# A change to a kernel

A Trainium2 kernel in raw Bass. Each change is traced through the code before it is run; then its result is given, and at the end why.

## The inputs

From the reference program:

~~~python
D_MODEL = 1024
BATCH = 1
SEQ = 256
DEPTH = 1
RET_HEADS = 4
RET_QK_DIM = 128
RET_V_DIM = 256
RET_CHUNK = 128
RET_QK_W = RET_HEADS * RET_QK_DIM
RET_V_W = RET_HEADS * RET_V_DIM
NA_HEADS = 8
NA_HEAD_DIM = 64
NA_W = NA_HEADS * NA_HEAD_DIM
GRID_W = 64
NA_WIN_ROWS = 8
NA_WIN_COLS = 16
NA_Q_BLOCK_COLS = 16
NA_K_BLOCK_COLS = 32
NA_REL_ROWS = 2 * NA_WIN_ROWS - 1
NA_REL_COLS = 2 * NA_WIN_COLS - 1
D_FF = 2816
RMS_EPS = 1e-6
ROPE_BASE = 10000.0
NEG_INF = -1e30
MIX_SPLITS = (RET_QK_W, RET_QK_W, RET_V_W, RET_V_W, NA_W, NA_W, NA_W, D_MODEL, D_MODEL)
MIX_IN_W = sum(MIX_SPLITS)
DEPTH_2 = 2
N_MIXERS = 2
N_A = (DEPTH_2 + 1) // 2
N_B = DEPTH_2 // 2
WIDTH = 3 * D_MODEL // 2
LRU_HEADS = 12
LRU_BLOCK = WIDTH // LRU_HEADS
CONV_A = 4
CONV_B = 3
LRU_C = 8.0
NORM_EPS = 1e-6
_drawn_inputs = setup_inputs
def setup_inputs(seed=0):
    out = dict(first_inputs(seed))
    for name, value in second_inputs(seed + 1).items():
        if name != "x":
            out[name + "_2"] = value
    return out
def setup_inputs(seed=0):
    import zlib
    import numpy as np
    out = dict(_drawn_inputs(seed))
    spreads = {}
    factors = {'na_rel_bias': 8.0,
     'ffn2_post_norm': 3.031,
     'norm_g_2': 3.491,
     'a_conv_b_2': 3.123,
     'a_gate_b_2': 8.0,
     'final_g_2': 2.836}
    for name, (base, spread) in spreads.items():
        noise = np.random.default_rng([zlib.crc32(name.encode()), seed]).standard_normal(out[name].shape)
        drawn = base * np.exp(spread * noise) if base else spread * noise
        out[name] = __import__('jax').numpy.asarray(drawn.astype(out[name].dtype))
    for name, factor in factors.items():
        out[name] = (out[name] * factor).astype(out[name].dtype)
    return out
~~~

## The kernel

This version passes the check below. Parts that the changes do not touch are left out, as marked.

~~~python
from contextlib import ExitStack
import numpy as np
import concourse.bass as bass
from concourse import mybir
F32 = mybir.dt.float32
F32R = mybir.dt.float32r
ALU = mybir.AluOpType
ACT = mybir.ActivationFunctionType
P = 128
S = 256
T = S // P
DM = 1024
KD = DM // P
FF = 2816
W2 = 1536
CH = W2 // P
RH, RQ, RV = 4, 128, 256
NH, ND = 8, 64
GW, GR = 64, S // 64
WIN = 16
QB, KB = 16, 32
NB = GW // QB
# ... lines 23 to 28 stand in the diff
UNIT = 512
GROUP = 4 * UNIT
RING = 6
STAGES = [("f1_in", 22), ("f1_out", 11), ("mix_in", 26), ("na_out", 2), ("ret_out", 4), ("mix_out", 4),
          ("f2_in", 22), ("f2_out", 11), ("a_in", 12), ("a_out", 6), ("b_in", 24), ("b_out", 6)]
# ... lines 34 to 46 stand in the diff
SPLIT_COUNTS = [("t0", 4), ("f1_in", 2), ("t1", 4), ("yret", 4), ("merged", 4), ("t2", 4),
                ("f2_in", 2), ("t3", 4), ("gate", 6), ("t4", 4), ("b_in", 12)]
FIRST_SPLIT = {name: sum(n for _, n in SPLIT_COUNTS[:i]) for i, (name, _) in enumerate(SPLIT_COUNTS)}
STRAIGHT, CHUNKS = 4, 18
CHUNKS_BEFORE = {"f1_in": 0, "f2_in": CHUNKS}
A_STRAIGHT, A_PAIRS = 4, 8
B_STRAIGHT, B_PAIRS = 4, 20
RELEASE = []
for _name, _n in STAGES:
    for _g in range(_n):
        if _name in CHUNKS_BEFORE and _g >= STRAIGHT:
            RELEASE.append(("chunk", CHUNKS_BEFORE[_name] + _g - STRAIGHT + 1))
        elif _name == "a_in" and _g >= A_STRAIGHT:
# ... lines 60 to 65 stand in the diff
            else:
                RELEASE.append(("acc", FIRST_ACC[_name] + (_g // 2 if _name.endswith("_in") else 0) + 1))
        else:
            RELEASE.append(("used", 1 + sum(kind == "used" for kind, _ in RELEASE)))
NORMS = [(0, False, 0.0, None), (1, True, 0.5, "f1_out"), (2, True, 1.0, "mix_out"), (3, True, 0.5, "f2_out"),
         (4, False, 1.0, "a_out"), (5, False, 1.0, "b_out")]
NEXT_GROUP = [FIRST_GROUP[name] for name in ("f1_in", "mix_in", "f2_in", "a_in", "b_in")] + [NG]
# ... lines 73 to 79 left out
def build(nc, weights, x_in, gains, ident_in, rot_in, colmask_in, dist_in, decay_in, lam_in, bias_in, gate_w_in,
          gate_b_in, conv_a_in, conv_ab_in, conv_b_in, out):
    with ExitStack() as ctx:
        base = nc.sbuf_base + (-nc.sbuf_base) % 32
        cursor = [base]
        def at(name, shape, dt, offset):
            return nc.alloc_sbuf_tensor_at(name, shape, dt, offset=offset)
# ... lines 87 to 92 left out
        def sem(name):
            return ctx.enter_context(nc.semaphore(name))
        w_lo = at("w_lo", [P, RING, GROUP], F32R, cursor[0])
        raw = sb("raw", [P, RING, GROUP])
        w_hi = sb("w_hi", [P, RING, GROUP], F32R)
        xT = sb("xT", [P, KD, 2, S], F32R)
# ... lines 99 to 103 left out
        ident, gain0 = ident_gain[:, 0:P], ident_gain[:, P:P + KD]
# ... lines 105 to 130 left out
        area = cursor[0] + (base - cursor[0]) % 1024
# ... lines 132 to 145 left out
        nqT = at("nqT", [P, UNITS, P], F32, area)
        nkT = at("nkT", [P, NH // 2, S], F32, area + 8192)
        nv = at("nv", [P, T, NH * ND], F32, area + 12288)
        yretT_hi = at("yretT_hi", [P, KD, S], F32R, area)
        yretT_lo = at("yretT_lo", [P, KD, S], F32R, area + 24576)
        rqT = at("rqT", [P, RH, S], F32, area + 16384)
        rkT = at("rkT", [P, RH, S], F32, area + 20480)
        m_ret = at("m_ret", [P, T, DM], F32, area + 16384)
        rv = at("rv", [P, T, RH * RV], F32, area + 24576)
        ynaT_hi = at("ynaT_hi", [P, NH // 2, S], F32R, area + 12288)
# ... lines 156 to 161 stand in the diff
        stage = at("stage", [P, T, 512], F32, area + 53248)
        rot_b = at("rot_b", [P, T, 512], F32, area + 57344)
        dist = at("dist", [P, 2, T, S], F32, temp_at + 4096)
        bias_raw = at("bias_raw", [P, 2, GR, KB], F32, area + 61440)
        bias_m = at("bias_m", [P, 2, GR, KB], F32, area + 62464)
# ... lines 167 to 186 left out
        acc = ctx.enter_context(nc.psum_tensor("acc", [P, T, 2, UNIT], F32))
        aux = ctx.enter_context(nc.psum_tensor("aux", [P, 4, UNIT], F32))
        landed = [sem(f"landed{i}") for i in range(RING)]
# ... lines 190 to 196 left out
        lo_done = sem("lo_done")
        group_used = sem("group_used")
        acc_full = [sem(f"acc_full{t}") for t in range(T)]
        acc_free_act = [sem(f"acc_free_act{t}") for t in range(T)]
        acc_free_dve = [sem(f"acc_free_dve{t}") for t in range(T)]
# ... lines 202 to 212 left out
        bank_full = sem("bank_full")
        bank_hi = sem("bank_hi")
        bank_free = sem("bank_free")
# ... lines 216 to 235 left out
        pad_set = sem("pad_set")
        rot_done = sem("rot_done")
        s_full = sem("s_full")
        s_reduced = sem("s_reduced")
        p_ready = sem("p_ready")
        pT_full = sem("pT_full")
# ... lines 242 to 247 stand in the diff
        ret_sq = sem("ret_sq")
        ret_std_s = sem("ret_std_s")
        y_ret_ready = sem("y_ret_ready")
        ret_acc_full = sem("ret_acc_full")
# ... lines 252 to 258 left out
        pair_full = sem("pair_full")
# ... lines 260 to 265 left out
        b_half_full = sem("b_half_full")
# ... lines 267 to 280 left out
        def wait_acc_free(pe, t, n):
            a = ACC_ORDER[:n].count("A")
            v = n - a
            if a:
                pe.wait_ge(acc_free_act[t], a)
            if v:
                pe.wait_ge(acc_free_dve[t], v)
        def act_frees(t, instruction):
            instruction.then_inc(acc_free_act[t], 1)
        def pair_bank(b):
            return acc[:, b % 4 // 2, b % 2]
        block = ctx.enter_context(nc.Block())
        @block.sync
        def _(sp):
            def load_x(t, h):
                part = slice(h * DM // 2, (h + 1) * DM // 2)
# ... lines 297 to 303 stand in the diff
                        sp.dma_start(nv_b[b][r * KB:(r + 1) * KB, :], nv[first:first + KB, r // 2, :])\
                            .then_inc(nv_spread, 16)
            sp.dma_start(ident_gain[:], ident_in).then_inc(ident_landed, 16)
            load_x(0, 0)
            sp.dma_start(raw[:, 0, 0:GROUP // 2], weights[0][:, 0:GROUP // 2]).then_inc(half_landed, 16)
            load_x(1, 0)
            sp.dma_start(raw[:, 0, GROUP // 2:], weights[0][:, GROUP // 2:]).then_inc(landed[0], 16)
            load_x(0, 1)
            load_x(1, 1)
            for g in range(1, RING):
# ... lines 314 to 323 stand in the diff
                part = slice(h * DM // 2, (h + 1) * DM // 2)
                sp.dma_start(out[0:P, part], tmp[:, 0, part]).then_inc(stored, 16)
            sp.wait_ge(last_out_dve, 1)
            sp.dma_start(out[P:2 * P, DM // 2:], tmp[:, 1, DM // 2:]).then_inc(stored, 16)
            sp.wait_ge(stored, 16 * 2 * T)
        @block.gpsimd
        def _(pool):
# ... lines 331 to 340 left out
            for dst, src in ((colmask, colmask_in), (conv_a, conv_a_in), (conv_ab, conv_ab_in),
                             (conv_b, conv_b_in), (gate_b, gate_b_in), (rot, rot_in)):
                pool.dma_start(dst[:], src).then_inc(consts_in, 16)
# ... lines 344 to 355 left out
            pool.wait_ge(bank_full, FIRST_FILL["t1"] + 4)
            pool.dma_start(dist[:], dist_in).then_inc(dist_in_s, 16)
            g.memset(nqT[64:128, :, 0:64], 0.0).then_inc(pad_set, 1)
            pool.wait_ge(pad_set, 1)
            g.memset(nqT[0:64, :, 64:128], 0.0).then_inc(pad_set, 1)
            pool.wait_ge(pad_set, 2)
            def mask_bias(s):
                pool.wait_ge(bias_in_s[s % 2], 16 * (s // 2 + 1))
                if s == 0:
                    pool.wait_ge(consts_in, 16 * 8)
                if s >= 2:
                    pool.wait_ge(s_reduced, s - 1)
                g.tensor_tensor(bias_m[:, s % 2], bias_raw[:, s % 2],
                                colmask[:, KINDS[s % NB]].unsqueeze(1).to_broadcast([P, GR, KB]), ALU.add).then_inc(bias_ready, 1)
                if s + 2 < UNITS:
                    load_bias(s + 2)
            mask_bias(0)
# ... lines 373 to 379 stand in the diff
                mask_bias(s)
            pool.wait_ge(xn_ready, 12)
            load_gains(3, 5, 6)
            pool.wait_ge(x_ready, 2 * 2 + 1)
            pool.dma_start(gate_w[:], gate_w_in).then_inc(gate_w_in_s, 16)
            pool.wait_ge(xn_ready, 16)
            load_gains(4, None, 7)
            def input_gates(chunks):
                for ch in chunks:
                    pool.wait_ge(g_taken, ch + 1)
                    step(g.tensor_tensor(ri[:, ch, 1], ri[:, ch, 1], u[:, ch], ALU.mult))
                    g.tensor_tensor(ri[:, ch, 1], ri[:, ch, 1], u[:, ch], ALU.add).then_inc(iu_ready, 1)
# ... lines 392 to 395 left out
        def _(act):
# ... lines 397 to 399 left out
            def round_group(g):
                act.wait_ge(landed[g % RING], 16 * (g // RING + 1))
                a.activation(w_hi[:, g % RING], raw[:, g % RING], ACT.Copy).then_inc(hi_done, 1)
# ... lines 403 to 406 left out
            def take_hi(stage_name, n, dst, bank, source=None, scale=1.0):
                act.wait_ge(bank_full, FIRST_FILL[stage_name] + n + 1)
                a.activation(dst, source if source is not None else aux[:, bank], ACT.Copy, scale=scale)\
                    .then_inc(bank_hi, 1)
            def norm(n, post, factor, stage_name):
                def root(t, which):
                    c = which * 2 + t
                    scale = rstd0[:, t:t + 1] if n == 1 and which == 0 else 1.0
# ... lines 415 to 418 left out
                def first(t):
                    if post:
                        act.wait_ge(acc_full[t], FIRST_ACC[stage_name] + 1)
                        root(t, 0)
                def second(t):
                    if post:
                        act.wait_ge(x_ready, 2 * (n - 1) + t + 1)
                    else:
                        act.wait_ge(acc_free_dve[t], ACC_ORDER[:FIRST_ACC[stage_name] + 1].count("V"))
                    root(t, 1)
                def parts(t):
                    if n == 5:
                        return
                    for h in range(2):
                        take_hi(f"t{n}", 2 * t + h, xT_hi[:, 4 * h:4 * h + 4, t * P:(t + 1) * P], 2 * t + h,
                                source=aux[:, 2 * t + h].rearrange("p (c q) -> p c q", c=4))
# ... lines 435 to 486 left out
            def swiglu(which, normed):
                st = f"{which}_in"
                g0, c0, f0 = FIRST_GROUP[st], FIRST_ACC[st], FIRST_FILL[st]
# ... lines 490 to 501 left out
                def hidden_hi(j, par):
                    act.wait_ge(bank_full, f0 + 1 + j)
                    dst = hT_hi[:, bass.ds(2 * j, 2), :] if not isinstance(j, int) else hT_hi[:, 2 * j:2 * j + 2, :]
# ... lines 505 to 533 left out
                if g0 == 0:
                    act.wait_ge(rstd0_row_full, 1)
                    a.activation(rstd0_row[:], aux[:, 2, 0:S], ACT.Copy).then_inc(rstd0_row_ready, 1)
# ... lines 537 to 552 left out
            g0, c0 = FIRST_GROUP["mix_in"], FIRST_ACC["mix_in"]
            def exp_step(s):
                act.wait_ge(s_reduced, s + 1)
                if s >= 2:
                    act.wait_ge(pT_full, s - 1)
                a.activation(prob[:, s % 2], neg_s[:, s % 2], ACT.Exp, bias=neg_max[:, s:s + 1], scale=-1.0,
                             accum_out=prob_sum[:, s:s + 1]).then_inc(p_ready, 1)
            def pair_hi(p):
                act.wait_ge(o_full, NB * (p + 1))
                if p == 0:
                    act.wait_ge(nv_spread, 16 * NB * GR)
                for e in range(2):
                    i = a.activation(ynaT_hi[64 * e:64 * e + 64, p, :], aux[64 * e:64 * e + 64, 3, e * S:(e + 1) * S],
                                     ACT.Copy)
                i.then_inc(y_hi, 1)
            def ret_squares(h):
                act.wait_ge(bank_full, FIRST_FILL["rp"] + h + 1)
# ... lines 570 to 576 left out
                act.wait_ge(ret_sq, h + 1)
            for c in range(13):
                for t in range(T):
                    par = c % 2
                    slot = 2 * c + t
# ... lines 582 to 594 stand in the diff
                        i = a.activation(y_ret[:, t, (c - 7) * 512:(c - 6) * 512], source, ACT.Tanh, scale=0.5)
                        i.then_inc(gate_ready[t], 1)
                    elif c >= 9:
                        dst, col = (m_ret, c - 9) if c < 11 else (m_na, c - 11)
                        act_frees(t, a.activation(dst[:, t, col * 512:(col + 1) * 512], source, ACT.Tanh, scale=0.5))
                    if 3 <= slot < 3 + RH:
# ... lines 601 to 610 stand in the diff
                        a.activation(ret_std[:], ret_sumsq[:], ACT.Sqrt, bias=eps4[:], scale=4.0 / RV)\
                            .then_inc(ret_std_s, 1)
# ... lines 613 to 619 stand in the diff
            for t in range(T):
                for h in range(2):
                    take_hi("merged", 2 * t + h, xT_hi[:, 4 * h:4 * h + 4, t * P:(t + 1) * P], 2 * t + h,
                            source=aux[:, 2 * t + h].rearrange("p (c q) -> p c q", c=4), scale=0.5)
                if t == 0:
                    round_to(FIRST_GROUP["mix_out"] + 4)
# ... lines 626 to 629 left out
            g0, c0, f0 = FIRST_GROUP["a_in"], FIRST_ACC["a_in"], FIRST_FILL["a_in"]
            def conv_start(f):
                if f < A_STRAIGHT:
                    act.wait_ge(bank_full, f0 + f + 1)
                else:
                    act.wait_ge(pair_full, f - A_STRAIGHT + 1)
                source = aux[:, f % 2] if f < A_STRAIGHT else pair_bank(f - A_STRAIGHT)
                for k in range(2):
                    ch = 2 * f + k
                    a.activation(u[:, ch], source[:, k * S:(k + 1) * S], ACT.Identity,
                                 bias=conv_ab[:, ch:ch + 1], scale=conv_a[:, ch, 3:4]).then_inc(conv_head, 1)
            def gates_of(ch):
                act.wait_ge(g_full, ch + 1)
                for k in range(2):
                    i = a.activation(ri[:, ch, k], aux[:, 2 + ch % 2, k * S:(k + 1) * S],
                                     ACT.Tanh if k else ACT.Sigmoid, bias=gate_b[:, ch, k:k + 1],
                                     scale=0.5 if k else 1.0)
                    if k == 1:
                        i.then_inc(g_taken, 1)
            def exp_tanh(ch):
                act.wait_ge(g_taken, ch + 1)
                a.activation(av[:, ch], ri[:, ch, 0], ACT.Exp, scale=lrate[:, ch:ch + 1]).then_inc(et_ready, 1)
                a.activation(ri[:, ch, 0], ri[:, ch, 0], ACT.Tanh, scale=lrate_half[:, ch:ch + 1]).then_inc(et_ready, 1)
# ... lines 653 to 656 left out
            def root(m):
                act.wait_ge(et_ready, 8 * (m + 1))
                a.activation(ri[:, 4 * m:4 * m + 4, 0], ri[:, 4 * m:4 * m + 4, 0], ACT.Sqrt,
                             bias=zero[:], scale=-1.0).then_inc(mult_ready, 1)
            def stage_columns(c, t):
                act.wait_ge(acc_full[t], c0 + c + 1)
                act_frees(t, a.activation(a_stage[c][:, t], acc[:, t, c], ACT.Copy))
            def gate_tanh(p):
                act.wait_ge(pair_full, p + 3)
                a.activation(yg[p], pair_bank(p + 2), ACT.Tanh, scale=0.5).then_inc(gate_tanh_ready, 1)
# ... lines 667 to 723 left out
            g0, c0, f0 = FIRST_GROUP["b_in"], FIRST_ACC["b_in"], FIRST_FILL["b_in"]
# ... lines 725 to 730 left out
            def b_hi(j, par):
                act.wait_ge(b_y_ready, 1 + j)
                dst = yT_hi[:, j, :] if isinstance(j, int) else yT_hi[:, bass.ds(j, 1), :].rearrange("p a q -> p (a q)")
# ... lines 734 to 783 left out
        def _(dve):
# ... lines 785 to 975 left out
            g0, c0 = FIRST_GROUP["mix_in"], FIRST_ACC["mix_in"]
            def copy_fill(name, n, copies):
                dve.wait_ge(bank_full, FIRST_FILL[name] + n + 1)
                for k, (dst, src) in enumerate(copies):
                    i = v.tensor_copy(dst, src)
                i.then_inc(bank_free, 1)
            def heads_of(bank):
                return aux[:, bank].rearrange("p (c q) -> p c q", c=4)
            def rotate(t, par, n):
                source = acc[:, t, par].rearrange("p (h s i) -> p h s i", h=RH, s=2)
                turned = rot_b[:, t].rearrange("p (h s i) -> p h s i", h=RH, s=2)
                v.tensor_tensor(stage[:, t].rearrange("p (a i) -> p a i", a=2 * RH),
                                acc[:, t, par].rearrange("p (a i) -> p a i", a=2 * RH),
                                rot[:, t, 0:1].to_broadcast([P, 2 * RH, 64]), ALU.mult)
                v.tensor_tensor(turned[:, :, 0], source[:, :, 1], rot[:, t, 2:3].to_broadcast([P, RH, 64]), ALU.mult)
                i = v.tensor_tensor(turned[:, :, 1], source[:, :, 0], rot[:, t, 1:2].to_broadcast([P, RH, 64]),
                                    ALU.mult)
                i.then_inc(acc_free_dve[t], 1)
            for c in range(13):
                for t in range(T):
                    par, slot = c % 2, 2 * c + t
                    if 2 <= slot < 2 + RH:
                        dve.wait_ge(dist_in_s, 16)
                        for h in (slot - 2,):
                            step(v.tensor_scalar(decay[:, h], dist[:, 0], log_gamma[:, h:h + 1], None, ALU.mult))
                            v.scalar_tensor_tensor(decay[:, h].rearrange("p a q -> p (a q)"),
                                                   dist[:, 1].rearrange("p a q -> p (a q)"),
# ... lines 1003 to 1032 stand in the diff
                        v.scalar_tensor_tensor(part, part, 1.0, acc[:, t, par], ALU.add, ALU.mult)\
                            .then_inc(acc_free_dve[t], 1)
# ... lines 1035 to 1041 stand in the diff
                        h = slot - 12
                        dve.wait_ge(bank_full, FIRST_FILL["rs"] + h + 1)
                        if h == 0:
                            dve.wait_ge(decay_done, RH)
# ... lines 1046 to 1052 stand in the diff
                            dve.wait_ge(o_full, s - 2)
                        v.tensor_copy(probT[:, (s - 1) % 2], aux[:, 2, 0:P]).then_inc(pT_copied, 1)
                    if 0 <= s < UNITS:
                        dve.wait_ge(s_full, s + 1)
# ... lines 1057 to 1059 left out
                        v.tensor_tensor_reduce(out=neg_s[:, s % 2], in0=aux[:, 1, 0:P],
                                               in1=bias_m[:, s % 2].rearrange("p a q -> p (a q)"), scale=-1.0,
                                               scalar=3e38, op0=ALU.add, op1=ALU.min,
                                               accum_out=neg_max[:, s:s + 1]).then_inc(s_reduced, 1)
                    if 0 <= s - 2 < UNITS and (s - 2) % NB == NB - 1:
                        p = (s - 2) // NB
                        dve.wait_ge(y_hi, p + 1)
                        for e in range(2):
                            rows, cols = slice(64 * e, 64 * e + 64), slice(e * S, (e + 1) * S)
                            i = v.tensor_tensor(ynaT_lo[rows, p, :], aux[rows, 3, cols],
                                                ynaT_hi[rows, p, :].bitcast(F32), ALU.subtract)
                        i.then_inc(y_taken, 1)
                    if 18 <= slot < 22:
# ... lines 1073 to 1077 left out
                        i.then_inc(bank_free, 1)
                        if h == RH - 1:
                            dve.wait_ge(bank_free, FIRST_FILL["rp"] + RH)
                    if slot == 22:
                        dve.wait_ge(ret_std_s, 1)
                        step(v.reciprocal(ret_rstd[:], ret_std[:]))
                        for tt in range(T):
                            for h in range(RH):
                                part = y_ret[:, tt, h * RV:(h + 1) * RV]
                                i = v.tensor_scalar(part, part, ret_rstd[:, tt, h:h + 1], None, ALU.mult)
                            i.then_inc(y_ret_ready, 1)
                    if slot in (24, 25):
                        tt = slot - 24
                        cols = slice(tt * P, (tt + 1) * P)
# ... lines 1092 to 1098 stand in the diff
                dve.wait_ge(acc_free_act[t], ACC_ORDER[:FIRST_ACC["na_out"]].count("A"))
                v.scalar_tensor_tensor(m_na[:, t], m_na[:, t], 1.0, acc[:, t].rearrange("p h n -> p (h n)"),
                                       ALU.add, ALU.mult).then_inc(acc_free_dve[t], 1)
            for t in range(T):
                dve.wait_ge(acc_free_dve[t], ACC_ORDER[:FIRST_ACC["na_out"] + 1].count("V"))
                if t == 1:
                    low_to(FIRST_GROUP["mix_out"] + 2)
                dve.wait_ge(ret_acc_full, t + 1)
# ... lines 1107 to 1116 left out
                for h in range(2):
                    cols, chunks = slice(t * P, (t + 1) * P), slice(4 * h, 4 * h + 4)
                    take_lo("merged", 2 * t + h, xT_lo[:, chunks, cols], xT_hi[:, chunks, cols], heads_of(2 * t + h),
                            scale=0.5)
# ... lines 1121 to 1123 left out
            g0, c0, f0 = FIRST_GROUP["a_in"], FIRST_ACC["a_in"], FIRST_FILL["a_in"]
            def conv_rest(f):
                dve.wait_ge(conv_head, 2 * f + 2)
                source = aux[:, f % 2] if f < A_STRAIGHT else pair_bank(f - A_STRAIGHT)
# ... lines 1128 to 1134 left out
                i.then_inc(bank_free if f < A_STRAIGHT else pair_taken, 1)
# ... lines 1136 to 1211 left out
            g0, c0, f0, q0 = FIRST_GROUP["b_in"], FIRST_ACC["b_in"], FIRST_FILL["b_in"], FIRST_SPLIT["b_in"]
# ... lines 1213 to 1321 left out
        def _(pe):
# ... lines 1323 to 1469 left out
            def first_columns(n, st):
                run = norm_transposes(n)
                g0 = FIRST_GROUP[st]
                def operand(t):
                    return lambda half: wait_operand(FIRST_FILL[f"t{n}"] + 2 * t + half + 1)
                wait_acc_free(pe, 0, FIRST_ACC[st])
                column_tile(g0, 0, 0, operand(0))
                column_tile(g0 + 2, 1, 0, lambda half: run(1) if half else None)
                wait_acc_free(pe, 1, FIRST_ACC[st])
                column_tile(g0, 0, 1, operand(1))
                column_tile(g0 + 2, 1, 1)
            def swiglu(which, n):
                st = f"{which}_in"
                g0, c0, f0 = FIRST_GROUP[st], FIRST_ACC[st], FIRST_FILL[st]
# ... lines 1484 to 1486 left out
                def hidden_transposes(j, par):
                    for t in range(T):
                        pe.wait_ge(acc_free_dve[t], prods0 + 1 + j)
                    pe.wait_ge(bank_free, f0 if isinstance(j, int) and j < 2 else f0 - 1 + j)
# ... lines 1491 to 1494 left out
                    i.then_inc(bank_full, 1)
                c_before = CHUNKS_BEFORE[st]
                def chunk(c):
                    pe.wait_ge(lo_done, g0 + STRAIGHT + c + 1)
                    if c < 2:
                        pe.wait_ge(acc_free_dve[c], n_dve + 2)
# ... lines 1501 to 1503 left out
                    for half in range(2):
                        dst = acc[:, c % 2, half]
# ... lines 1506 to 1520 left out
                def wait_chunk(g):
                    if g < STRAIGHT // 2:
                        pe.wait_ge(bank_free, f0 + g + 1)
# ... lines 1524 to 1526 left out
                          lambda t: pe.wait_ge(up_summed, c_before + CHUNKS - 1 + t))
            swiglu("f1", 0)
            g0, c0 = FIRST_GROUP["mix_in"], FIRST_ACC["mix_in"]
            def transposes(bank, source, n_free):
                pe.wait_ge(bank_free, n_free)
# ... lines 1532 to 1549 stand in the diff
            def prob_transposes(s):
                pe.wait_ge(p_scaled, s + 1)
                if s:
                    pe.wait_ge(pT_copied, s)
                m.transpose(aux[:, 2, 0:P], prob[:, s % 2], ident[:]).then_inc(pT_full, 1)
            def attend(s):
                p, b = s // NB, s % NB
                pe.wait_ge(pT_copied, s + 1)
                if s == 0:
                    pe.wait_ge(nv_spread, 16 * NB * GR)
                elif b == 0:
                    pe.wait_ge(y_taken, p)
                tokens = aux[:, 3].rearrange("p (a c) -> p a c", c=GW)[:, :, b * QB:(b + 1) * QB]
# ... lines 1563 to 1579 stand in the diff
                    h = slot - 12
                    pe.wait_ge(bank_free, FIRST_FILL["rs"] + h)
                    for k in range(T):
                        i = m.matmul(aux[:, 0, k * S:(k + 1) * S], rkT[:, h, k * P:(k + 1) * P], rqT[:, h, :],
                                     start=True, stop=True)
                    i.then_inc(bank_full, 1)
                if 18 <= slot < 22:
                    h = slot - 18
                    pe.wait_ge(bank_free, FIRST_FILL["rp"] + h)
                    if h == 0:
                        for t in range(T):
                            pe.wait_ge(acc_free_act[t], ACC_ORDER[:c0 + 7].count("A"))
                    for t in range(T):
                        for k in range(T):
# ... lines 1594 to 1619 stand in the diff
                wait_acc_free(pe, t, FIRST_ACC["na_out"])
                if t == 0:
                    pe.wait_ge(y_taken, NH // 2)
                for n in range(2):
                    out_tile("na_out", n, t, ynaT_hi, ynaT_lo, NH // 2, acc_target, lambda t: (acc_full[t], 1))
            def aux_target(t, half):
                return aux[:, 2 * t + half]
            def merged_transposes(t):
                for h in range(2):
                    pe.wait_ge(merged_ready, 2 * t + h + 1)
                    bank = 2 * t + h
# ... lines 1631 to 1633 left out
                    i.then_inc(bank_full, 1)
            pe.wait_ge(bank_free, FIRST_FILL["yret"] + 4)
# ... lines 1636 to 1640 left out
            for t in range(T):
                wait_acc_free(pe, t, FIRST_ACC["mix_out"])
                for n in range(4):
                    pe.wait_ge(bank_free, FIRST_FILL["merged"] + 2 * t + n // 2 + 1)
                    out_tile("mix_out", n, t, xT_hi, xT_lo, KD, acc_target, lambda t: (acc_full[t], 1),
                             (lambda: norm_transposes(2)(0)) if t == 1 and n == 3 else None)
# ... lines 1647 to 1649 left out
            g0, c0, f0 = FIRST_GROUP["a_in"], FIRST_ACC["a_in"], FIRST_FILL["a_in"]
            n_act = ACC_ORDER[:c0].count("A")
            def staged_transposes(c):
                for t in range(T):
                    wait_acc_free(pe, t, c0 + c + 1)
                for f in (2 * c, 2 * c + 1):
                    pe.wait_ge(bank_free, f0 + max(0, f - 1))
# ... lines 1657 to 1661 left out
                    i.then_inc(bank_full, 1)
            def lru_gates(ch):
                if ch < 8:
                    pe.wait_ge(bank_free, f0 + ch // 2 + 1)
# ... lines 1666 to 1674 left out
            def pair_product(b, half):
                g = g0 + A_STRAIGHT + b
                if half == 0:
                    pe.wait_ge(lo_done, g + 1)
                    if b < 4:
                        pe.wait_ge(acc_free_act[b // 2], n_act + 1 + b % 2)
                    else:
                        pe.wait_ge(pair_taken, b - 3)
                dst, slot = pair_bank(b)[:, half * S:(half + 1) * S], g % RING
# ... lines 1684 to 1704 left out
            g0, c0, f0 = FIRST_GROUP["b_in"], FIRST_ACC["b_in"], FIRST_FILL["b_in"]
            n_dve = ACC_ORDER[:c0].count("V")
            def b_transposes(j, par):
                for t in range(T):
                    pe.wait_ge(acc_free_dve[t], n_dve + 1 + j)
                if isinstance(j, int) and j < 2:
                    pe.wait_ge(bank_free, f0)
# ... lines 1712 to 1717 left out
                i.then_inc(bank_full, 1)
            def b_pair(n):
                g = g0 + B_STRAIGHT + n
                pe.wait_ge(lo_done, g + 1)
                if n < 2:
                    pe.wait_ge(acc_free_dve[n], n_dve + 2)
                else:
                    pe.wait_ge(b_summed, n - 1)
                for half in range(2):
                    dst = acc[:, n % 2, half]
# ... lines 1728 to 1732 left out
                    i.then_inc(b_half_full, 1)
# ... lines 1734 to 1739 left out
            out_stage("b_out", yT_hi, yT_lo, CH, lambda n: pe.wait_ge(bank_free, f0 + 2 * n + 2),
                      free=lambda t: pe.wait_ge(b_summed, B_PAIRS - 1 + t))
def _stream(inputs):
    def columns(w, order):
        w = w.reshape(KD, P, -1)[:, :, order]
        w = w.reshape(2, 4, P, order.shape[0], UNIT).transpose(3, 0, 2, 1, 4)
        return w.reshape(-1, P, GROUP)
    def pairs(w, order):
        w = w.reshape(KD, P, -1)[:, :, order]
        return w.transpose(2, 1, 0, 3).reshape(-1, P, GROUP)
    def rows(w):
        return w.reshape(-1, 2, P, DM).transpose(0, 2, 1, 3).reshape(-1, P, GROUP)
    def blocks(parts, width, at):
        each = at[1] // width
        return np.array([[p * at[1] + b * width + i for p in parts for i in range(width)] for b in range(each)])
    ff = blocks((0, 1), 256, (0, FF))[:STRAIGHT // 2]
    ff_chunks = blocks((0, 1), P, (0, FF))[STRAIGHT:]
# ... lines 1757 to 1764 stand in the diff
    b_pairs = np.stack([blocks(parts, P, (0, W2)) for parts in ((1, 2), (3, 0))], axis=1)[B_STRAIGHT // 2:]
# ... lines 1766 to 1772 stand in the diff
def _bias_windows(rel):
    rows = rel[:, REL_R // 2 - (GR - 1):REL_R // 2 + GR]
    padded = np.pad(rows, ((0, 0), (0, 0), (GW - 1 - REL_C // 2, GW - 1 - REL_C // 2)))
    p, b, e, r, c, key_r, key_c = np.ix_(range(NH // 2), range(NB), range(2), range(GR), range(QB), range(GR), range(KB))
    windows = padded[2 * p + e, key_r - r + GR - 1, np.array(KEY0)[b] + key_c - (b * QB + c) + GW - 1]
    return windows.reshape(UNITS, P, GR, KB)
def _by_chunk(v):
    v = np.asarray(v)
    return np.moveaxis(v.reshape(v.shape[:-1] + (CH, P)), (-1, -2), (0, 1))
# ... lines 1782 to 1824 left out
~~~

## The check

Each version is built for the chip and then run in the instruction-level simulator with its race detector on. The run must end, and the outputs must be finite and agree with the reference within bounds. A version can fail by a data race, a semaphore race, a deadlock, NaN or inf, wrong values, a read of memory that it has not written, or a refusal by the build. The simulator fills memory that was never written with NaN and refuses most reads of bytes that still belong to an earlier tile. The race detector takes semaphore waits and drains, with what follows from them, as order. Queue order serves between TensorE's matmuls and transposes, except in the row-tile case below; on another engine it does not order a compute instruction's write after an earlier compute instruction's read, whatever the distance. It also counts as data races, when nothing orders them, two engines on one PSUM bank and 32-partition quadrant, reads included; two matmuls from different row tiles of one tiling mode into one bank and quadrant; and two Pool instructions in which different Q7 cores both read or both write the same 16 partitions, the cores being counted from each operand's start partition. A wait on an engine's compute instruction covers its earlier compute instructions. Most reads of SBUF or PSUM bytes last written under another tensor's name are refused, padding included.

## Change 1, to the kernel above

~~~diff
--- before.py
+++ after.py
@@ -23,6 +23,7 @@
 KEY0 = [min(max(b * QB - WIN // 2, 0), GW - KB) for b in range(NB)]
 KINDS = [0, 1, 1, 2]
 UNITS = NH // 2 * NB
+FIRST_UNIT = 7
 REL_R, REL_C = 15, 31
 EPS = 1e-6
 BIG = 1e30
@@ -34,13 +35,13 @@
 NG = sum(n for _, n in STAGES)
 FIRST_GROUP = {name: sum(n for _, n in STAGES[:i]) for i, (name, _) in enumerate(STAGES)}
 GROUPS = dict(STAGES)
-ACC_READERS = {"f1_in": "V" * 2, "f1_out": "V", "mix_in": "AAAVVAAVVAAAA", "na_out": "V", "mix_out": "V",
+ACC_READERS = {"f1_in": "V" * 2, "f1_out": "V", "mix_in": "AVVVVAAVVAAAA", "na_out": "V", "mix_out": "V",
                "f2_in": "V" * 2, "f2_out": "V", "a_in": "AA", "a_out": "V", "b_in": "V" * 2, "b_out": "V"}
 ACC_ORDER = "".join(ACC_READERS.values())
 FIRST_ACC = {}
 for _name in ACC_READERS:
     FIRST_ACC[_name] = sum(len(v) for k, v in ACC_READERS.items() if k in FIRST_ACC)
-FILL_COUNTS = [("t0", 4), ("f1_in", 2), ("t1", 4), ("nq", 2), ("nk", 2), ("rq", 2), ("rk", 2), ("rs", 4), ("rp", 4),
+FILL_COUNTS = [("t0", 4), ("f1_in", 2), ("t1", 4), ("rq", 2), ("rk", 2), ("rs", 4), ("rp", 4),
                ("yret", 4), ("merged", 4), ("t2", 4), ("f2_in", 2), ("t3", 4),
                ("a_in", 4), ("t4", 4), ("b_in", 12)]
 FIRST_FILL = {name: sum(n for _, n in FILL_COUNTS[:i]) for i, (name, _) in enumerate(FILL_COUNTS)}
@@ -60,6 +61,8 @@
             RELEASE.append(("pair", _g - A_STRAIGHT + 1))
         elif _name == "b_in" and _g >= B_STRAIGHT:
             RELEASE.append(("b_half", 2 * (_g - B_STRAIGHT + 1)))
+        elif _name == "mix_in" and _g in (4, 6):
+            RELEASE.append(("acc0", FIRST_ACC[_name] + _g // 2 + 1))
         elif _name.endswith("_in") and _g % 2 or _name.endswith("_out") and _g == _n - 1:
             if _name == "ret_out":
                 RELEASE.append(("ret", T))
@@ -156,6 +159,7 @@
         ynaT_lo = at("ynaT_lo", [P, NH // 2, S], F32R, temp_at + 4096)
         decay = at("decay", [P, RH, T, S], F32, area + 32768)
         m_na = at("m_na", [P, T, DM], F32, area + 32768)
+        nqk_part = at("nqk_part", [P, T, 2, S], F32, area + 40960)
         y_ret = at("y_ret", [P, T, RH * RV], F32, area + 40960)
         nv_b = [at(f"nv_b{b}", [P, NH * ND], F32, place)
                 for b, place in enumerate((area + 49152, area + 51200, area + 64512, temp_at + 2048))]
@@ -242,6 +246,7 @@
         pT_copied = sem("pT_copied")
         p_scaled = sem("p_scaled")
         nv_spread = sem("nv_spread")
+        nqk_copied = sem("nqk_copied")
         o_full = sem("o_full")
         y_hi = sem("y_hi")
         y_taken = sem("y_taken")
@@ -297,7 +302,7 @@
                 sp.dma_start(x[:, t, part], x_in[t * P:(t + 1) * P, part]).then_inc(x_landed[t][h], 16)
             def spread_nv():
                 for t in range(T):
-                    sp.wait_ge(acc_free_act[t], ACC_ORDER[:FIRST_ACC["mix_in"] + 3].count("A"))
+                    sp.wait_ge(acc_free_act[t], ACC_ORDER[:FIRST_ACC["mix_in"] + 1].count("A"))
                 for b in range(NB):
                     for r in range(GR):
                         first = r % 2 * GW + KEY0[b]
@@ -314,10 +319,10 @@
                 sp.dma_start(raw[:, g, :], weights[g]).then_inc(landed[g], 16)
             for g in range(RING, NG):
                 kind, n = RELEASE[g - RING]
-                sp.wait_ge({"used": group_used, "acc": acc_full[1], "ret": ret_acc_full, "pair": pair_full, "b_half": b_half_full,
+                sp.wait_ge({"used": group_used, "acc": acc_full[1], "acc0": acc_full[0], "ret": ret_acc_full, "pair": pair_full, "b_half": b_half_full,
                             "chunk": chunk_full}[kind], n)
                 sp.dma_start(raw[:, g % RING, :], weights[g]).then_inc(landed[g % RING], 16)
-                if g - RING == FIRST_GROUP["mix_in"] + 5:
+                if g - RING == FIRST_GROUP["mix_in"] + 1:
                     spread_nv()
             for h in range(2):
                 sp.wait_ge(xn_ready, 2 * 2 * 5 + h + 1)
@@ -373,7 +378,7 @@
             mask_bias(1)
             for n in range(2 * T):
                 t = n % T
-                pool.wait_ge(acc_free_dve[t], ACC_ORDER[:FIRST_ACC["mix_in"] + 4 + n // T].count("V"))
+                pool.wait_ge(acc_free_dve[t], ACC_ORDER[:FIRST_ACC["mix_in"] + (2, 5)[n // T]].count("V"))
                 g.tensor_tensor(stage[:, t], stage[:, t], rot_b[:, t], ALU.add).then_inc(rot_done, 1)
                 mask_bias(n + 2)
             for s in range(2 * T + 2, UNITS):
@@ -582,13 +587,12 @@
                     round_to(g0 + 2 * c + 4 + t)
                     source = acc[:, t, par]
                     act.wait_ge(acc_full[t], c0 + c + 1)
-                    if c < 2:
-                        if c:
-                            act.wait_ge(bank_full, FIRST_FILL["nq"] + t + 1)
-                        i = a.activation(stage[:, t], source, ACT.Copy, scale=ND ** -0.5 if c == 0 else 1.0)
-                        act_frees(t, i)
-                    elif c == 2:
+                    if c == 0:
                         act_frees(t, a.activation(nv[:, t], source, ACT.Copy))
+                    elif c in (2, 3):
+                        for half in range(2):
+                            a.activation(nqk_part[:, t, half], acc[:, t, half, S:2 * S], ACT.Copy,
+                                         scale=ND ** -0.5 if c == 3 else 1.0).then_inc(nqk_copied, 1)
                     elif c in (5, 6):
                         act_frees(t, a.activation(rv[:, t, (c - 5) * 512:(c - 4) * 512], source, ACT.Copy))
                     elif c in (7, 8):
@@ -601,10 +605,11 @@
                         h = slot - 3
                         act.wait_ge(decay_arg, h + 1)
                         a.activation(decay[:, h], decay[:, h], ACT.Exp).then_inc(decay_done, 1)
-                    if 6 <= slot < 6 + 16:
-                        exp_step(slot - 6)
-                    if 8 <= slot < 24 and (slot - 8) % NB == NB - 1:
-                        pair_hi((slot - 8) // NB)
+                    if 0 <= slot - FIRST_UNIT < UNITS:
+                        exp_step(slot - FIRST_UNIT)
+                    n = slot - FIRST_UNIT - 2
+                    if 0 <= n < UNITS and n % NB == NB - 1:
+                        pair_hi(n // NB)
                     if 18 <= slot < 22:
                         ret_squares(slot - 18)
                     if slot == 22:
@@ -613,7 +618,7 @@
                     if slot in (24, 25):
                         tt = slot - 24
                         for h in range(2):
-                            bank = 0 if h == 0 else 3
+                            bank = h
                             take_hi("yret", 2 * tt + h, yretT_hi[:, 4 * h:4 * h + 4, tt * P:(tt + 1) * P], bank,
                                     source=aux[:, bank].rearrange("p (c q) -> p c q", c=4))
             round_to(FIRST_GROUP["mix_out"] + 1)
@@ -1003,30 +1008,39 @@
                                                    log_gamma[:, RH + h:RH + h + 1],
                                                    decay[:, h].rearrange("p a q -> p (a q)"), ALU.mult, ALU.add)\
                                 .then_inc(decay_arg, 1)
-                    if slot == 3:
-                        for tt in range(T):
-                            if tt == 0:
-                                dve.wait_ge(pad_set, 2)
-                            queries = aux[:, tt].rearrange("p (n q) -> p n q", n=UNITS)
-                            copy_fill("nq", tt, [(nqT[64 * e:64 * e + 64, :, 64 * e + 32 * tt:64 * e + 32 * tt + 32],
-                                                  queries[64 * e:64 * e + 64]) for e in range(2)])
-                    if slot == 5:
-                        for tt in range(T):
-                            copy_fill("nk", tt, [(nkT[:, :, tt * P:(tt + 1) * P], heads_of(tt))])
-                    n = slot - 7
+                    n = slot - FIRST_UNIT - 1
                     if 0 <= n < UNITS:
                         dve.wait_ge(p_ready, n + 1)
                         step(v.reciprocal(prob_rec[:, n:n + 1], prob_sum[:, n:n + 1]))
                         v.tensor_scalar(prob[:, n % 2], prob[:, n % 2], prob_rec[:, n:n + 1], None, ALU.mult)\
                             .then_inc(p_scaled, 1)
                     low_to(g0 + 2 * c + 4 + t)
-                    if c in (3, 4):
+                    if c in (1, 4):
                         dve.wait_ge(acc_full[t], c0 + c + 1)
-                        if c == 3:
-                            dve.wait_ge(bank_full, FIRST_FILL["nk"] + t + 1)
-                        else:
+                        if c == 4:
                             dve.wait_ge(bank_full, FIRST_FILL["rq"] + t + 1)
-                        rotate(t, par, T * (c - 3) + t)
+                        rotate(t, par, T * (c // 4) + t)
+                    if c == 2:
+                        if t == 0:
+                            dve.wait_ge(pad_set, 2)
+                        for half in range(2):
+                            p = 2 * t + half
+                            dve.wait_ge(nqk_copied, p + 1)
+                            queries = nqT[:, NB * p:NB * (p + 1)].rearrange("p b (e r c) -> p e r b c", e=2, r=GR)
+                            for e in range(2):
+                                rows = slice(64 * e, 64 * e + 64)
+                                i = v.tensor_tensor(queries[rows, e],
+                                                    acc[rows, t, half, 0:S].rearrange("p (r b c) -> p r b c", r=GR, b=NB),
+                                                    nqk_part[rows, t, half].rearrange("p (r b c) -> p r b c", r=GR, b=NB),
+                                                    ALU.add)
+                        i.then_inc(acc_free_dve[t], 1)
+                    if c == 3:
+                        for half in range(2):
+                            p = 2 * t + half
+                            dve.wait_ge(nqk_copied, 4 + p + 1)
+                            i = v.scalar_tensor_tensor(nkT[:, p], acc[:, t, half, 0:S], ND ** -0.5,
+                                                       nqk_part[:, t, half], ALU.mult, ALU.add)
+                        i.then_inc(acc_free_dve[t], 1)
                     if c in (7, 8):
                         dve.wait_ge(gate_ready[t], 2 + c - 6)
                         part = y_ret[:, t, (c - 7) * 512:(c - 6) * 512]
@@ -1035,7 +1049,7 @@
                         if c == 8 and t == 1:
                             for tt in range(T):
                                 dve.wait_ge(acc_free_dve[tt], ACC_ORDER[:c0 + c + 1].count("V"))
-                    if 8 <= slot < 12:
+                    if slot in (6, 7, 10, 11):
                         name, dst = ("rq", rqT) if slot < 10 else ("rk", rkT)
                         copy_fill(name, t, [(dst[:, :, t * P:(t + 1) * P], heads_of(0))])
                     if 12 <= slot < 16:
@@ -1046,7 +1060,7 @@
                         flat = decay[:, h].rearrange("p a q -> p (a q)")
                         v.scalar_tensor_tensor(flat, aux[:, 0], RQ ** -0.5, flat, ALU.mult, ALU.mult)\
                             .then_inc(bank_free, 1)
-                    s = slot - 6
+                    s = slot - FIRST_UNIT
                     if 0 <= s - 1 < UNITS:
                         dve.wait_ge(pT_full, s)
                         if s - 1 >= 2:
@@ -1092,7 +1106,7 @@
                         for h in range(2):
                             chunks = slice(4 * h, 4 * h + 4)
                             take_lo("yret", 2 * tt + h, yretT_lo[:, chunks, cols], yretT_hi[:, chunks, cols],
-                                    heads_of(0 if h == 0 else 3))
+                                    heads_of(h))
             low_to(FIRST_GROUP["ret_out"] + 4)
             for t in range(T):
                 dve.wait_ge(acc_full[t], FIRST_ACC["na_out"] + 1)
@@ -1532,18 +1546,25 @@
                 for c in range(4):
                     i = m.transpose(aux[:, bank, c * P:(c + 1) * P], source[:, c * P:(c + 1) * P], ident[:])
                 i.then_inc(bank_full, 1)
-            def query_transposes(t):
-                pe.wait_ge(bank_free, FIRST_FILL["nq"])
-                bank = aux[:, t].rearrange("p (h b r c) -> p h r b c", h=NH // 2, b=NB, r=2)
-                for p in range(NH // 2):
-                    i = m.transpose(bank[:, p], stage[:, t, p * P:(p + 1) * P], ident[:])
-                i.then_inc(bank_full, 1)
+            def pair_group(c, t):
+                g = g0 + 2 * c + t
+                pe.wait_ge(lo_done, g + 1)
+                for half in range(2):
+                    dst = acc[:, t, half]
+                    for k in range(KD):
+                        w = slice(2 * P * k + P * half, 2 * P * k + P * (half + 1))
+                        m.matmul(dst, w_hi[:, g % RING, w], xT[:, k].rearrange("p a q -> p (a q)"),
+                                 start=k == 0, stop=False)
+                        i = m.matmul(dst[:, 0:S], w_lo[:, g % RING, w], xT[:, k, 0], start=False, stop=k == KD - 1)
+                i.then_inc(acc_full[t], 1)
             def scores(s):
                 p, b = s // NB, s % NB
                 if s:
                     pe.wait_ge(s_reduced, s)
                 else:
-                    pe.wait_ge(bank_free, FIRST_FILL["nk"] + 2)
+                    pe.wait_ge(acc_free_dve[0], ACC_ORDER[:c0 + 4].count("V"))
+                if s == NB * 2:
+                    pe.wait_ge(acc_free_dve[1], ACC_ORDER[:c0 + 4].count("V"))
                 keys = nkT[:, p].rearrange("p (r c) -> p r c", r=GR)[:, :, KEY0[b]:KEY0[b] + KB]
                 m.matmul(aux[:, 1, 0:P].rearrange("p (r c) -> p r c", r=GR), nqT[:, s], keys,
                          start=True, stop=True).then_inc(s_full, 1)
@@ -1563,17 +1584,9 @@
                 m.matmul(tokens, nv_b[b][:, p * P:(p + 1) * P], probT[:, s % 2].rearrange("p (a c) -> p a c", c=QB),
                          start=True, stop=True).then_inc(o_full, 1)
             def extras(slot):
-                if slot == 3:
-                    for t in range(T):
-                        pe.wait_ge(acc_free_act[t], 1)
-                        query_transposes(t)
-                if slot == 4:
-                    for t in range(T):
-                        pe.wait_ge(acc_free_act[t], 2)
-                        transposes(t, stage[:, t], FIRST_FILL["nk"])
-                if 8 <= slot < 12:
+                if slot in (6, 7, 10, 11):
                     t = slot % 2
-                    n = slot - 8
+                    n = slot - 6 if slot < 10 else slot - 8
                     pe.wait_ge(rot_done, n + 1)
                     transposes(0, stage[:, t], FIRST_FILL["rq"] + n)
                 if 12 <= slot < 16:
@@ -1594,26 +1607,28 @@
                             i = m.matmul(aux[:, 0, t * RV:(t + 1) * RV], decay[:, h, k, t * P:(t + 1) * P],
                                          rv[:, k, h * RV:(h + 1) * RV], start=k == 0, stop=k == T - 1)
                     i.then_inc(bank_full, 1)
-                s = slot - 6
+                s = slot - FIRST_UNIT
                 if 0 <= s < 16:
                     scores(s)
                 if 0 <= s - 1 < 16:
                     prob_transposes(s - 1)
                 if 0 <= s - 2 < 16:
                     attend(s - 2)
-                if slot == 24:
-                    pe.wait_ge(y_taken, NH // 2)
                 if slot in (24, 25):
                     t = slot - 24
                     pe.wait_ge(y_ret_ready, t + 1)
                     for h in range(2):
-                        transposes(0 if h == 0 else 3, y_ret[:, t, h * 512:(h + 1) * 512],
+                        transposes(h, y_ret[:, t, h * 512:(h + 1) * 512],
                                    FIRST_FILL["yret"] + 2 * t)
             first_columns(1, "mix_in")
-            extras(3)
-            for c in range(2, 13):
+            for c in (2, 3):
                 for t in range(T):
-                    wait_acc_free(pe, t, c0 + c - 1)
+                    wait_acc_free(pe, t, c0 + c)
+                    pair_group(c, t)
+                    extras(2 * c + t)
+            for c in range(4, 13):
+                for t in range(T):
+                    wait_acc_free(pe, t, c0 + max(c - 1, 4))
                     column_tile(g0 + 2 * c, c % 2, t)
                     extras(2 * c + t)
             for t in range(T):
@@ -1757,8 +1772,9 @@
     mix_starts = {"rq": 0, "rk": 512, "rv": 1024, "rg": 2048, "nq": 3072, "nk": 3584, "nv": 4096,
                   "gr": 4608, "gn": 5632}
     mix = np.array([np.arange(mix_starts[n] + 512 * c, mix_starts[n] + 512 * (c + 1))
-                    for n, c in (("nq", 0), ("nk", 0), ("nv", 0), ("rq", 0), ("rk", 0), ("rv", 0), ("rv", 1),
+                    for n, c in (("nv", 0), ("rq", 0), ("rk", 0), ("rv", 0), ("rv", 1),
                                  ("rg", 0), ("rg", 1), ("gr", 0), ("gr", 1), ("gn", 0), ("gn", 1))])
+    nqk = np.arange(mix_starts["nq"], mix_starts["nv"]).reshape(4, 2 * P)
     a_cols = np.array([np.arange(W2 + 512 * c, W2 + 512 * (c + 1)) for c in range(2)])
     a_pairs = np.concatenate([np.arange(W2 + 1024, 2 * W2), np.arange(W2)]).reshape(A_PAIRS, 2 * P)
     b_cols = blocks((0, 1, 3, 2), P, (0, W2))[:B_STRAIGHT // 2]
@@ -1766,7 +1782,8 @@
     b_pairs = b_pairs.reshape(B_PAIRS, 2 * P)
     a = {k: np.asarray(v) for k, v in inputs.items()}
     return np.concatenate([
-        columns(a["ffn1_w_in"][0], ff), pairs(a["ffn1_w_in"][0], ff_chunks), rows(a["ffn1_w_out"][0]), columns(a["w_mix_in"][0], mix),
+        columns(a["ffn1_w_in"][0], ff), pairs(a["ffn1_w_in"][0], ff_chunks), rows(a["ffn1_w_out"][0]), columns(a["w_mix_in"][0], mix[:2]),
+        pairs(a["w_mix_in"][0], nqk), columns(a["w_mix_in"][0], mix[2:]),
         rows(a["w_na_out"][0]), rows(a["w_ret_out"][0]), rows(a["w_mix_out"][0]),
         columns(a["ffn2_w_in"][0], ff), pairs(a["ffn2_w_in"][0], ff_chunks), rows(a["ffn2_w_out"][0]), columns(a["a_w_in_2"][0], a_cols), pairs(a["a_w_in_2"][0], a_pairs),
         rows(a["a_w_out_2"][0]), columns(a["b_w_in_2"][0], b_cols), pairs(a["b_w_in_2"][0], b_pairs), rows(a["b_w_out_2"][0])])
~~~

### Trace

1. Hunks in order.
- FIRST_UNIT = 7.
- ACC_READERS for mix_in becomes "AVVVVAAVVAAAA"; fills nq and nk leave FILL_COUNTS.
- RELEASE gets "acc0" for mix_in groups 4 and 6.
- New SBUF tensor nqk_part at area+40960 and new semaphore nqk_copied.
- SP: spread_nv waits for column 0 and is issued after g-RING == mix+1.
- Pool: the rotation adds wait for V counts through columns 1 and 4.
- ACT: nv at c 0, nqk_part copies at c 2 and 3, unit steps shifted, yret banks 0/1.
- DVE: rotates at c 1 and 4, nqT and nkT built from acc, rq/rk copies at slots 6, 7, 10, 11, shifted units, yret banks.
- PE: pair_group, new waits in scores, transposes at slots 6, 7, 10, 11, shifted units, yret banks, new loop.
- Stream: order nv, rq, four nqk pair groups, rk and the rest.

2. Stream and product. `nqk` is columns 3072..4095 as [4, 256]: groups g0+4, g0+5 are nq, g0+6, g0+7 are nk. `pairs` puts k at 256k and the half at +128, which equals `2 * P * k + P * half`. The moving operand has 512 columns (hi, lo), one bank. w_lo adds to 0:256. The sum of the two halves of the bank is the product. Closed.

3. Layout and scale. Does nqT keep its order? Unit row is (e r c) = 2*4*16 = 128; tokens are (r b c) = 4*4*16 = 256. Each side has three free dims. The two off-diagonal 64-blocks stay zero from Pool (`pad_set` 2). The old code scaled q by 1/8; now nk is `acc * ND**-0.5 + part`, with part scaled only at c == 3. Scores keep their value.

4. nqk_part bytes: 2*2*256*4 = 4096, so 40960..45056; decay ends at 40960, y_ret starts there. Overwrite at c 3: ACT waits acc_full[t] = c0+4, PE had waited acc_free_dve through c 2, whose reads include nqk_part. y_ret at c 7: PE for c 7 waited through c 5, which covers the V of c 3. ACT reads a bank before DVE does: `dve.wait_ge(nqk_copied, p + 1)`, then `4 + p + 1`; while DVE reads half 0, ACT is in another bank. Closed.

5. acc slots. pair_group(2,t) writes both halves and waits c0+2, covering nv (A) and rq (V). c 3 waits c0+3, c 4 and c 5 wait c0+4, c 6 waits c0+5. There are still 13 fills per t. Closed.

6. Releases. Group g0+4 is read only for t 0, so acc_full[0] >= c0+3; g0+5 uses acc_full[1] >= c0+3; g0+6 and g0+7 use +4. "used" entries fall by two and column_tile calls by two columns. spread_nv waits acc_free_act through c 0, after the load for g0+7 has been issued; ACT slots 0 and 1 round only groups at most around g0+5, already issued. Who occupied the nv_b bytes then is in left-out lines; t1's fills are consumed before column 0 of t 1, so no fault shows.

7. Rotation handshake. Does the first unit still come early enough for Pool? Pool's printed lines after mask_bias(0) and mask_bias(1):
 `for n in range(2 * T):` wait acc_free_dve, `g.tensor_tensor(stage[:, t], ...).then_inc(rot_done, 1)`, `mask_bias(n + 2)`.
 And in mask_bias: `if s >= 2: pool.wait_ge(s_reduced, s - 1)`.
 Trip n=0: t 0, after DVE's rotate(0) at c 1; rot_done = 1; then mask_bias(2) waits s_reduced >= 1. Trip n=1 makes rot_done = 2, only after mask_bias(2) has returned, since Pool executes its waits in its own stream order.

8. PE side. Slot 6: `pe.wait_ge(rot_done, n + 1)` with n = 0 needs 1, satisfied. No scores, as s = 6-7 = -1.
 Slot 7: pair_group(3,1), then extras(7). Its first true block is `if slot in (6, 7, 10, 11)`: t = 1, n = 7-6 = 1, so `pe.wait_ge(rot_done, 2)`. Only after it, in the same extras call, stands `s = slot - FIRST_UNIT` = 0 and `scores(0)`, which increments s_full to 1.

9. Where does s_reduced = 1 come from? DVE: `if 0 <= s < UNITS: dve.wait_ge(s_full, s + 1)` with s = 7-7 = 0 at slot 7, then tensor_tensor_reduce `.then_inc(s_reduced, 1)`. So s_reduced >= 1 needs s_full >= 1, hence scores(0). DVE at slot 7 also sits first in copy_fill("rq", 1), which waits for the fill that PE has not issued.
 The ring: PE waits rot_done 2; Pool, before that increment, waits s_reduced 1; DVE needs s_full 1; PE issues scores(0) after the rot_done wait. No member can move.

10. Could the count differ from the unchanged schedule's? There scores(0) was at slot 6, while rot_done 2 was needed at slot 9; s_reduced 1 came three slots ahead, and rot_done 3 at slot 10 needed s_reduced 2 from slot 7. The change moves the need for rot_done 2 to slot 7 and scores(0) to slot 7 as well, behind it. Could a skipped call of mask_bias(2) open the ring? The loop body calls it unconditionally; s=2 meets `s >= 2`. The ring stands on every schedule.

11. Remaining places. stage overwrite at c 4 waits bank_full rq+t+1, after the PE read. Units run slots 7..24, within 25; pair_hi falls at 12, 16, 20, 24. yret in bank 1 at slot 24 follows prob_transposes(15), whose p_scaled 16 implies s_reduced 16. Bank 3 is next written for ret_out, after na_out's `pe.wait_ge(y_taken, NH // 2)`. scores(0) and scores(8) wait for acc_free_dve[0] and [1] through c 3, covering nqT and nkT pairs 0-1 and 2-3. nv at c 0 is written by ACT after acc_full; the area's former holders are in left-out lines.

12. Weighing. Data layout, PSUM banks, accumulation and buffer reuse close on the printed lines. The one fault is the cycle of steps 7 to 9: PE slot 7 on rot_done 2, Pool in mask_bias(2) on s_reduced 1, DVE on unit 0's scores. It depends on no timing and is met in the mix_in stage before any output. The forecast is a deadlock.

Verdict before the run: it deadlocks (chance of passing: 3 in 100).

### Result

The version deadlocked.

~~~text
DeadlockException: Deadlock detected!
simulate(): machine quiescent with 10 timeline(s) still parked — deadlock:
  Core 0: DVE waits for PE, PE waits for PL, PL waits for DVE.
  Core 0: DVE is stuck at I-2308 (TensorCopy, kernel.py:985): bank_full (Sem135) is 11 and must be >= 12. PE I-4848 (Matmult, kernel.py:1547) would add 1, but comes 4 instructions after I-4844, where PE is stuck; 38 more instructions would add to it.
  Core 0: PE is stuck at I-4844 (EventSemaphore, just before kernel.py:1547): rot_done (Sem163) is 1 and must be >= 2. PL I-514 (TensorTensor, kernel.py:382) would add 1, but comes 2 instructions after I-510, where PL is stuck; 2 more instructions would add to it.
  Core 0: PL is stuck at I-510 (TensorTensor, kernel.py:373): s_reduced (Sem165) is 0 and must be >= 1. DVE I-8650 (ISA, kernel.py:1074) would add 1, but comes 3 instructions after I-2308, where DVE is stuck; 15 more instructions would add to it.
  Core 0: ACT is stuck at I-985 (Activation, kernel.py:563): s_reduced (Sem165) is 0 and must be >= 1. DVE I-8650 (ISA, kernel.py:1074) would add 1, but comes 3 instructions after I-2308, where DVE is stuck; 15 more instructions would add to it.
  Core
~~~

## Trying a fix

Steps 7 to 9 already found this ring. In the message, PE's `rot_done` is 1 of 2; PL and ACT each have `s_reduced` at 0 of 1; DVE's `bank_full` is 11 of 12. Pool must issue the second rotation add before `mask_bias(2)`; the later masks keep their order.

~~~diff
--- before.py
+++ after.py
@@ -381,6 +381,7 @@
                 pool.wait_ge(acc_free_dve[t], ACC_ORDER[:FIRST_ACC["mix_in"] + (2, 5)[n // T]].count("V"))
                 g.tensor_tensor(stage[:, t], stage[:, t], rot_b[:, t], ALU.add).then_inc(rot_done, 1)
-                mask_bias(n + 2)
-            for s in range(2 * T + 2, UNITS):
+                if n:
+                    mask_bias(n + 1)
+            for s in range(2 * T + 1, UNITS):
                 mask_bias(s)
             pool.wait_ge(xn_ready, 12)
~~~

Both rq adds now precede `mask_bias(2)`, so slot 7 passes. The third add needs `s_reduced` 1, the fourth needs 2 from slot 8, before PE slots 10 and 11. Masks 2, 3 and 4 still precede units 2, 3 and 4 at slots 9, 10 and 11; the rest start at 5, so none is lost. The risk is a hidden race or stale bytes from left-out lines, such as `rot` being read at column 1 or the earlier `spread_nv`. Passing is likely. Chance of passing: 82 in 100.

The patched version passed the check.

The run confirms that the ring is gone: both rq adds precede `mask_bias(2)`, and no mask was lost. The try's doubts over `rot` and `spread_nv` rested on left-out lines; the pass settles them for the simulator only, as the patched version was not run on a chip. The patch cures the fault without a new wait. It gives up only the early place of masks 2 to 4 and their bias loads, each now one add later; no other place shows the slip.

## Why change 1 failed

The rule comes from the code and the message: each engine's stream stops at its unmet wait, so an increment queued behind that wait cannot help to meet it. Before the change `scores(0)` ran at slot 6 and `rot_done` 2 was first needed at slot 9, which left room for `mask_bias(2)` between the adds. A chip would hang too (not run). The Trainium skill's "Debugging Trainium Hangs" names unsatisfiable semaphore waits as a usual cause.

The trace in hindsight. Steps 7 to 9 decided it, and they hold. So do step 10's old distances: `scores(0)` at slot 6, `rot_done` 2 at slot 9, `rot_done` 3 at slot 10.

Steps 6 and 11 rested partly on left-out lines, for the former holders of the `nv_b` bytes and of the area under `nv`. The patched version keeps all of those lines and passed, so these doubts are settled for the simulator, as are the `nqk_part` reuse and the release counts.

To carry over. When a change moves consumers to earlier slots or producers to later ones, list what a third engine's in-order stream does between the increments they need, and check that none of its waits depends on work queued behind the moved consumer.
